# A change to a kernel

A Trainium2 kernel in raw Bass. Each change is traced through the code before it is run; then its result is given, and at the end why.

## The inputs

From the reference program:

~~~python
D_MODEL = 1024
BATCH = 1
SEQ = 1024
DEPTH = 1
DEC_BATCH = 8
DEC_SEQ = 4
PAST_LEN = 8192
PAGE_SIZE = 128
C_A = D_MODEL
C_B = (3 * D_MODEL) // 2
CONV_WIDTH = 31
CHUNK = 128
N_GROUPS = 8
GROUP_DIM = C_B // N_GROUPS
D_FF = 4 * D_MODEL
P_DIM = 256
D_IN = 2 * C_A + 2 * C_B + 2 * D_MODEL
EPS = 1e-6
kernel_name = "gated_conformer_gmlp_decoder_step"
_drawn_inputs = setup_inputs
def setup_inputs(seed: int = 0) -> dict:
    key = jax.random.key(seed)
    ks = jax.random.split(key, 32)
    def nrm(k, shape, scale):
        return (jax.random.normal(k, shape, dtype=jnp.float32) * scale).astype(jnp.float32)
    def gain(k, shape):
        return 1.0 + nrm(k, shape, 0.05)
    L = DEPTH
    return {
        "x_prompt": nrm(ks[0], (BATCH, SEQ, D_MODEL), 1.0),
        "x_sample": nrm(ks[1], (DEC_BATCH, DEC_SEQ, D_MODEL), 1.0),
        "state_conv": nrm(ks[2], (L, DEC_BATCH, CONV_WIDTH - 1, C_A), 0.5),
        "p_prompt": nrm(ks[3], (L, BATCH, SEQ, P_DIM), 1.0),
        "p_sample": nrm(ks[4], (L, DEC_BATCH, DEC_SEQ, P_DIM), 1.0),
        "g_mix": gain(ks[5], (L, D_MODEL)),
        "w_in": nrm(ks[6], (L, D_MODEL, D_IN), D_MODEL ** -0.5),
        "b_in": nrm(ks[7], (L, D_IN), 0.02),
        "conv_w": nrm(ks[8], (L, CONV_WIDTH, C_A), CONV_WIDTH ** -0.5),
        "conv_b": nrm(ks[9], (L, C_A), 0.02),
        "ln_a_g": gain(ks[10], (L, C_A)),
        "ln_a_b": nrm(ks[11], (L, C_A), 0.02),
        "w_a_out": nrm(ks[12], (L, C_A, D_MODEL), C_A ** -0.5),
        "ln_v_g": gain(ks[13], (L, C_B)),
        "ln_v_b": nrm(ks[14], (L, C_B), 0.02),
        "w_s": nrm(ks[15], (L, N_GROUPS, CHUNK, CHUNK), CHUNK ** -0.5),
        "b_s": 1.0 + nrm(ks[16], (L, N_GROUPS, CHUNK), 0.1),
        "w_b_out": nrm(ks[17], (L, C_B, D_MODEL), C_B ** -0.5),
        "w_o": nrm(ks[18], (L, D_MODEL, D_MODEL), D_MODEL ** -0.5),
        "g_ffn": gain(ks[19], (L, D_MODEL)),
        "w_ff1": nrm(ks[20], (L, D_MODEL, D_FF), D_MODEL ** -0.5),
        "w_ff2": nrm(ks[21], (L, D_FF, D_MODEL), D_FF ** -0.5),
        "g_ple": gain(ks[22], (L, D_MODEL)),
        "w_ple": nrm(ks[23], (L, P_DIM, D_MODEL), P_DIM ** -0.5),
        "w_ple_gate": nrm(ks[24], (L, D_MODEL, D_MODEL), D_MODEL ** -0.5),
        "b_ple_gate": nrm(ks[25], (L, D_MODEL), 0.02),
        "g_final": gain(ks[26], (D_MODEL,)),
    }
def setup_inputs(seed=0):
    import zlib
    import numpy as np
    out = dict(_drawn_inputs(seed))
    spreads = {}
    factors = {'conv_b': 4.678,
     'ln_a_g': 3.268,
     'ln_a_b': 8.0,
     'ln_v_b': 2.836,
     'g_ple': 27.215,
     'b_ple_gate': 64.0}
    for name, (base, spread) in spreads.items():
        noise = np.random.default_rng([zlib.crc32(name.encode()), seed]).standard_normal(out[name].shape)
        drawn = base * np.exp(spread * noise) if base else spread * noise
        out[name] = __import__('jax').numpy.asarray(drawn.astype(out[name].dtype))
    for name, factor in factors.items():
        out[name] = (out[name] * factor).astype(out[name].dtype)
    return out
~~~

## The kernel

This version passes the check below. Parts that the changes do not touch are left out, as marked.

~~~python
from contextlib import ExitStack
import concourse.bass as bass
from concourse import mybir
F32 = mybir.dt.float32
F32R = mybir.dt.float32r
ALU = mybir.AluOpType
ACT = mybir.ActivationFunctionType
AX_X = mybir.AxisListType.X
P = 128
D = 1024
C_B = 1536
D_FF = 4096
P_DIM = 256
SEQ = 1024
DEC_B, DEC_S = 8, 4
NS = DEC_B * DEC_S
T = SEQ + NS
CHUNK = 128
N_CHUNKS = SEQ // CHUNK
GROUPS = 8
TAPS = 31
HIST = TAPS - 1
EPS = 1e-6
KD = D // P
KB = C_B // P
KF = D_FF // P
KP = P_DIM // P
NC = 3
TC = T // NC
UNIT = 8
FG = 4
NG = KF // FG
B_LIN, B_GATE, B_U, B_V, B_GA, B_GB = 0, KD, 2 * KD, 2 * KD + KB, 2 * KD + 2 * KB, 3 * KD + 2 * KB
# ... lines 34 to 46 stand in the diff
    JOB[_name] = (_n0, _n1)
    _n0 += _a
    _n1 += _b
SPLIT = {}
_n = 0
for _name, _k in (("H1", KD), ("GB", KB), ("A", KD), ("M", KD), ("H2", KD), ("P", KP), ("F", KF), ("H3", KD)):
    SPLIT[_name] = _n
    _n += _k
W0 = {}
# ... lines 56 to 58 left out
    W0[_name] = _n
    _n += _k
N_UNITS = _n
Y_DVE = 5
NORM = {"norm1": 0, "var": 1, "norm2": 2, "norm3": 3, "norm4": 4}
def build(nc, io):
    ctx = ExitStack()
    with ctx:
        ROW = T * 4
        base = (nc.sbuf_base + 31) // 32 * 32
        def at(name, shape, dt, off):
            return nc.alloc_sbuf_tensor_at(name, shape, dt, offset=base + off)
        def rows(name, first, n, dt=F32):
# ... lines 72 to 77 stand in the diff
        conv_in = rows("conv_in", 26, 2)
        t0 = 28 * ROW
        glu = at("glu", [P, HIST + T + 2], F32, t0)
# ... lines 81 to 95 left out
        ws_raw = at("ws_raw", [P, 1, GROUPS * NS], F32, t0 + 47104)
# ... lines 97 to 105 left out
        mix = rows("mix", 0, KD)
        xc = rows("xc", 8, KD)
        ssq_b, sB_st, sq_b = rows("ssq_b", 41, 1), rows("sB_st", 42, 1), rows("sq_b", 43, 1)
        diag_b, rstd_b = rows("diag_b", 41, 1), rows("rstd_b", 43, 1)
# ... lines 110 to 126 stand in the diff
        w_hi = at("w_hi", [P, 2, UNIT * P], F32R, c0 + 8192)
        w_lo = at("w_lo", [P, 2, UNIT * P], F32R, c0 + 16384)
        c1 = c0 + 24576
        ones = at("ones", [P, P], F32, c1)
        ident = at("ident", [P, P], F32, c1 + 1024)
        cols = at("cols", [P, N_BIN + 8 * KD], F32, c1 + 512)
        taps = at("taps", [P, KD, 32], F32, t1 + 9728)
        tok = at("tok", [P, 2, 16], F32, c1 + 1600)
        diag = rows("diag", 26, 1)
# ... lines 136 to 141 left out
        G_MIX, G_FFN, G_PLE, G_FIN, LNA_G, LNA_B, B_PLE = (N_BIN + KD * n for n in range(7))
        ps = ctx.enter_context(nc.psum_tensor("ps", [P, 2, NC, 512], F32))
        pm = ctx.enter_context(nc.psum_tensor("pm", [P, 2, 512], F32))
        def scratch(name, n):
            return nc.dram_tensor(name, (n, P, T), F32, kind="Internal").ap()
        sA_d, sB_d, conv_d, u_d = scratch("sA_d", KD), scratch("sB_d", KD), scratch("conv_d", KD), scratch("u_d", KB)
        def sem(name):
            return ctx.enter_context(nc.semaphore(name))
        w_loaded = [sem("w_loaded0"), sem("w_loaded1")]
        w_hi_done = sem("w_hi_done")
        w_ready = sem("w_ready")
        w_passed = sem("w_passed")
        psum_ready = [sem("psum_ready0"), sem("psum_ready1")]
        psum_free = [sem("psum_free0"), sem("psum_free1")]
        x_loaded = [sem(f"x_loaded{i}") for i in range(4)]
        const_loaded = sem("const_loaded")
# ... lines 158 to 160 left out
        ws_zero, wm_masked, wm_split = sem("ws_zero"), sem("wm_masked"), sem("wm_split")
        ident_set = sem("ident_set")
        tok_ready, rms_ready, diag_ready = sem("tok_ready"), sem("rms_ready"), sem("diag_ready")
        rs_ready = sem("rs_ready")
        sq_done, ssq_done = sem("sq_done"), sem("ssq_done")
        val_ready = sem("val_ready")
        hi_ready, lo_ready = sem("hi_ready"), sem("lo_ready")
        glu_done, tap_set, conv_step = sem("glu_done"), sem("tap_set"), sem("conv_step")
# ... lines 169 to 175 left out
        pm_ready, pm_free = [sem("pm_ready0"), sem("pm_ready1")], [sem("pm_free0"), sem("pm_free1")]
        vtok_copied, ln_step = sem("vtok_copied"), sem("ln_step")
        vhi_done, vlo_done = sem("vhi_done"), sem("vlo_done")
        vout = sem("vout")
        u_back = [sem(f"u_back{i}") for i in range(3)]
# ... lines 181 to 186 stand in the diff
        x_done = sem("x_done")
        y_ready, y_pool, rstd_set, y_stored = sem("y_ready"), sem("y_pool"), sem("rstd_set"), sem("y_stored")
        block = ctx.enter_context(nc.Block())
        def pieces(ap):
            return ap.rearrange("p (c t) -> p c t", c=NC)
        def row(tile, k):
            if isinstance(k, int):
                return tile[:, k, :]
            return tile[:, bass.ds(k, 1), :].rearrange("p a t -> p (a t)")
        def drow(dram, k):
            if isinstance(k, int):
                return dram[k, :, :]
            return dram[bass.ds(k, 1), :, :].rearrange("a p t -> p (a t)")
        def col(first, k):
            if isinstance(k, int):
                return cols[:, first + k:first + k + 1]
            return cols[:, bass.ds(first + k, 1)]
        def bank(slot):
            return ps[:, slot, :, 0:TC]
        def ready(eng, stage_name, slot, n):
            eng.wait_ge(psum_ready[slot], JOB[stage_name][slot] + n + 1)
        @block.sync
        def _(sp):
# ... lines 210 to 214 left out
            with sp.Fori(1, N_UNITS // 2) as i:
                for s in range(2):
                    src = sp.snap(2 * i + s)
                    unit = io["weights"][bass.ds(src, 1)].rearrange("a p n -> p (a n)")
                    sp.wait_ge(w_ready, 2 * i + s - 1)
                    sp.dma_start(w_raw[:, s, :], unit).then_inc(w_loaded[s], 16)
            for k in range(Y_DVE):
                sp.wait_ge(y_ready, k + 1)
# ... lines 223 to 236 stand in the diff
                pool.wait_ge(w_hi_done, u + 1)
                pool.tensor_tensor(w_lo[:, s, :], w_raw[:, s, :], w_hi[:, s, :].bitcast(F32), ALU.subtract)\
# ... lines 239 to 244 stand in the diff
            pool.affine_select(out=m1, in_=m1, compare_op=ALU.is_ge, fill=0.0, base=0,
                               pattern=[[0, GROUPS], [1, CHUNK]], channel_multiplier=-1).then_inc(wm_masked, 1)
            pool.affine_select(out=m2, in_=m2, compare_op=ALU.is_ge, fill=0.0, base=0,
                               pattern=[[0, GROUPS], [1, NS]], channel_multiplier=-1).then_inc(wm_masked, 1)
            pool.wait_ge(wm_masked, 2)
            pool.tensor_copy(wm_hi[:, :, :], m1).then_inc(wm_split, 1)
            pool.tensor_copy(ws_hi[:, :, :], m2).then_inc(wm_split, 1)
# ... lines 252 to 258 stand in the diff
            for k in range(Y_DVE, KD):
                pool.wait_ge(xg_done, k - Y_DVE + 1)
                pool.tensor_tensor(y[:, k, :], x[:, k, :], rstd[:, 0, :], ALU.mult).then_inc(y_pool, 1)
# ... lines 262 to 268 stand in the diff
                    for c in range(NC):
                        last = pe.matmul(ps[:, slot, c, 0:TC], w[:, s, n * P:(n + 1) * P],
                                         a[:, k, c * TC:(c + 1) * TC],
                                         start=start and w is w_hi and a is hi, stop=stop and w is w_lo)
                        if first is None:
                            first = last
                return first, last
            def product(stage_name, slot, n, u, s, hi, lo, base_k, between=()):
                free(stage_name, slot, n)
                pe.wait_ge(w_ready, u + 1)
                for k in range(KD):
                    pe.wait_ge(lo_ready, base_k + k + 1)
                    first, last = tile_product(slot, s, k, hi, lo, k, k == 0, k == KD - 1)
                    if k == 0:
                        first.then_inc(w_passed, 1)
                    if k == KD - 1:
# ... lines 285 to 303 stand in the diff
                for c in range(NC):
# ... lines 305 to 333 stand in the diff
            with pe.Fori(0, KB // 2) as i:
                for j in range(2):
                    product("V", j, i, W0["V"] + 2 * i + j, j, h1_hi, h1_lo, SPLIT["H1"])
            mean_over_features("mean", conv_mean, conv_sum, 1 + KD)
            def transpose_group(n, g):
# ... lines 339 to 346 left out
                for q in range(4):
                    last = pe.transpose(pm[:, b, q * P:(q + 1) * P], v_chunk[:, 4 * g + q, :], ident[:, :])
# ... lines 349 to 379 left out
            for unit in range(KB):
                pe.wait_ge(w_ready, W0["B"] + unit + 1)
# ... lines 382 to 392 stand in the diff
                    if n == 0:
                        first.then_inc(w_passed, 1)
                    if k == KB - 1:
                        last.then_inc(psum_ready[m % 2], 1)
            with pe.Fori(0, KD // 2) as i:
                for j in range(2):
                    product("AO", j, i, W0["AO"] + 2 * i + j, j, a_hi, a_lo, SPLIT["A"])
# ... lines 400 to 436 stand in the diff
                    first, last = tile_product(m % 2, unit % 2, (m * KP + k) % UNIT, p_hi, p_lo, k, k == 0, k == KP - 1)
# ... lines 438 to 456 stand in the diff
                for b in range(DEC_B):
                    act.dma_start(m2[b * DEC_S:(b + 1) * DEC_S, :, b * DEC_S:(b + 1) * DEC_S],
                                  io["wsT"][0:DEC_S, :, 0:DEC_S]).then_inc(wm_loaded, 16)
# ... lines 460 to 494 stand in the diff
                    out = drow(dst, i if first else act.snap(i))
                    act.wait_ge(psum_free[s], JOB["A"][s] + 2 * i + 2 + s)
                    act.dma_start(out, gate_st[:, s, :]).then_inc(gate_stored[s], 16)
                if not first:
# ... lines 499 to 619 left out
            def staged(m, par, dram, dst, loaded, freed, count):
                src = drow(dram, m if isinstance(m, int) else act.snap(m))
                act.wait_ge(freed, count)
                act.dma_start(dst[:, par, :], src).then_inc(loaded[par], 16)
            for m in range(2):
                staged(m, m, sA_d, sA_st, sA_loaded, gated, KD + 1)
            def mixed_high(m):
                act.wait_ge(mix_done, m + 1)
                act.activation(row(m_hi, m), row(mix, m), ACT.Copy).then_inc(hi_ready, 1)
            with act.Fori(0, KD // 2 - 1) as i:
                for s in range(2):
                    mixed_high(2 * i + s)
# ... lines 632 to 661 stand in the diff
                    act.wait_ge(hi_ready, SPLIT["F"] + FG * g + j + 1)
            with act.Fori(0, NG) as g:
# ... lines 664 to 691 stand in the diff
                act.activation(sq_g[:, s, :], row(x, m), ACT.Square).then_inc(sq_done, 1)
            with act.Fori(0, KD // 2) as i:
# ... lines 694 to 699 left out
            for k in range(Y_DVE, KD):
                act.wait_ge(y_pool, k - Y_DVE + 1)
                act.dma_start(io["y"][k], y[:, k, :]).then_inc(y_stored, 16)
            act.wait_ge(y_stored, 16 * KD)
        @block.vector
        def _(dve):
# ... lines 706 to 724 stand in the diff
                dve.tensor_tensor(dst[:, 0, 0:SEQ].rearrange("p (c t) -> p c t", c=full),
                                  ident[:, :].unsqueeze(1).to_broadcast([P, full, P]),
# ... lines 727 to 739 stand in the diff
                        dve.scalar_tensor_tensor(out=val[:, s, :], in0=row(src, 2 * i + s), scalar=col(gain, 2 * i + s),
                                                 in1=rstd[:, 0, :], op0=ALU.mult, op1=ALU.mult).then_inc(val_ready, 1)
                    for s in range(2):
                        dve.wait_ge(hi_ready, SPLIT[name] + 2 * i + s + 1)
# ... lines 744 to 753 stand in the diff
            with dve.Fori(0, KD) as i:
                step = CONV_STEPS * i
                dve.tensor_copy(tap[:, :], taps[:, bass.ds(i, 1), :].rearrange("p a n -> p (a n)")).then_inc(tap_set, 1)
                dve.wait_ge(psum_free[1], JOB["A"][1] + 2 * i + 2)
# ... lines 758 to 874 left out
            def add_square(m):
                dve.wait_ge(sq_done, KD * NORM["var"] + m + 1)
                dve.wait_ge(ssq_done, 10 * NORM["var"] + 2 + m)
                dve.tensor_tensor(ssq_b[:, 0, :], ssq_b[:, 0, :], sq_b[:, 0, :], ALU.add).then_inc(ssq_done, 1)
            centre(0)
            with dve.Fori(1, KD) as m:
                centre(m)
# ... lines 882 to 888 stand in the diff
                dve.wait_ge(psum_free[s], JOB["B"][s] + n + 1 + s)
# ... lines 890 to 899 stand in the diff
                gate_b(m)
            with dve.Fori(0, KD) as k:
                dve.wait_ge(hi_ready, SPLIT["A"] + k + 1)
                dve.tensor_tensor(row(a_lo, k), row(xc, k), row(a_hi, k).bitcast(F32), ALU.subtract).then_inc(lo_ready, 1)
            with dve.Fori(0, KD // 2) as i:
                for s in range(2):
# ... lines 906 to 909 left out
                    dve.wait_ge(psum_free[s], JOB["AO"][s] + i + 1 + s)
                    dve.sem_inc(gated, 1)
                    dve.tensor_tensor(row(mix, m), row(mix, m), val[:, s, :], ALU.add).then_inc(mix_done, 1)
                    dve.wait_ge(hi_ready, SPLIT["M"] + m + 1)
# ... lines 914 to 947 stand in the diff
                    add_to_x(g, m)
            wide_low(NG - 1)
            dve.memset(ssq[:, 0, :], 0.0).then_inc(ssq_done, 2)
# ... lines 951 to 977 stand in the diff
def kernel(**inputs):
    import numpy as np
# ... lines 980 to 993 left out
    order = [b + m for m in range(KD) for b in (B_GATE, B_LIN, B_GA, B_GB)]
# ... lines 995 to 1021 left out
    io = {}
    arrays = {k: np.ascontiguousarray(v) for k, v in arrays.items()}
    for k, v in arrays.items():
        io[k] = nc.dram_tensor(k, v.shape, mybir.dt.from_np(v.dtype), kind="ExternalInput").ap()
    for k, shape in outs.items():
        io[k] = nc.dram_tensor(k, shape, F32, kind="ExternalOutput").ap()
# ... lines 1028 to 1035 left out
~~~

## The check

Each version is built for the chip and then run in the instruction-level simulator with its race detector on. The run must end, and the outputs must be finite and agree with the reference within bounds. A version can fail by a data race, a semaphore race, a deadlock, NaN or inf, wrong values, a read of memory that it has not written, or a refusal by the build. The simulator fills memory that was never written with NaN and refuses most reads of bytes that still belong to an earlier tile. The race detector takes semaphore waits and drains, with what follows from them, as order. Queue order serves between TensorE's matmuls and transposes, except in the row-tile case below; on another engine it does not order a compute instruction's write after an earlier compute instruction's read, whatever the distance. It also counts as data races, when nothing orders them, two engines on one PSUM bank and 32-partition quadrant, reads included; two matmuls from different row tiles of one tiling mode into one bank and quadrant; and two Pool instructions in which different Q7 cores both read or both write the same 16 partitions, the cores being counted from each operand's start partition. A wait on an engine's compute instruction covers its earlier compute instructions. Most reads of SBUF or PSUM bytes last written under another tensor's name are refused, padding included.

## Change 1, to the kernel above

~~~diff
--- before.py
+++ after.py
@@ -34,13 +34,11 @@
 N_BIN = 4 * KD + 2 * KB
 N_TOK = -(-T // P)
 STAGES = [
-    ("norm1", 2, 0), ("A", 2 * KD, 2 * KD), ("V", KB // 2, KB // 2), ("mean", 1, 0),
-    ("U", KB // 2, KB // 2), ("B", KD // 2 + 2, KD // 2), ("AO", KD // 2, KD // 2),
-    ("O", KD // 2, KD // 2), ("norm2", 2, 0), ("F", NG * (FG + KD) // 2, NG * (FG + KD) // 2),
-    ("PE", KD // 2 + 2, KD // 2), ("G", KD // 2, KD // 2), ("norm4", 2, 0),
+    ("A", 2 * KD, 2 * KD), ("V", KB // 2, KB // 2), ("mean", 1, 0),
+    ("U", KB // 2, KB // 2), ("B", KD // 2, KD // 2), ("AO", KD // 2, KD // 2),
+    ("O", KD // 2, KD // 2), ("F", NG * (FG + KD) // 2, NG * (FG + KD) // 2),
+    ("PE", KD // 2, KD // 2), ("G", KD // 2, KD // 2),
 ]
-STEPS_B, EVEN_B = (2, 4), {0: 0, 2: 1, 4: 3, 6: 5}
-STEPS_PE, EVEN_PE = (1, 3), {0: 0, 2: 2, 4: 4, 6: 5}
 JOB = {}
 _n0 = _n1 = 0
 for _name, _a, _b in STAGES:
@@ -72,6 +70,7 @@
             return at(name, [P, n, T], dt, first * ROW)
         h1_hi, h1_lo = rows("h1_hi", 0, KD, F32R), rows("h1_lo", 8, KD, F32R)
         x1 = rows("x1", 16, KD)
+        x1g_hi, x1g_lo = rows("x1g_hi", 28, KD, F32R), rows("x1g_lo", 36, KD, F32R)
         sig, lin = rows("sig", 16, 1), rows("lin", 17, 1)
         gate_st = rows("gate_st", 18, 2)
         vt = rows("vt", 16, KB)
@@ -110,17 +109,16 @@
         a_hi, a_lo = rows("a_hi", 16, KD, F32R), rows("a_lo", 28, KD, F32R)
         sA_st = rows("sA_st", 24, 2)
         m_hi, m_lo = rows("m_hi", 8, KD, F32R), rows("m_lo", 36, KD, F32R)
-        x_st = rows("x_st", 22, 2)
         rstd, ssq, val = rows("rstd", 24, 1), rows("ssq", 25, 1), rows("val", 26, 2)
         x = rows("x", 28, KD)
-        h2_hi, h2_lo = rows("h2_hi", 0, KD, F32R), rows("h2_lo", 8, KD, F32R)
-        f_hi, f_lo = rows("f_hi", 16, FG, F32R), rows("f_lo", 20, FG, F32R)
-        relu = rows("relu", 24, 1)
+        xg_hi, xg_lo = rows("xg_hi", 0, KD, F32R), rows("xg_lo", 16, KD, F32R)
+        f_hi, f_lo = rows("f_hi", 8, FG, F32R), rows("f_lo", 12, FG, F32R)
+        relu = rows("relu", 42, 1)
         p_raw = rows("p_raw", 36, KP)
         p_hi, p_lo = rows("p_hi", 38, KP, F32R), rows("p_lo", 40, KP, F32R)
-        pe_out = rows("pe_out", 16, KD)
-        h3_hi, h3_lo = rows("h3_hi", 0, KD, F32R), rows("h3_lo", 8, KD, F32R)
+        pe_out = rows("pe_out", 8, KD)
         sq_g = rows("sq_g", 36, 2)
+        z_g = rows("z_g", 42, 2)
         y = rows("y", 0, KD)
         c0 = 44 * ROW
         w_raw = at("w_raw", [P, 2, UNIT * P], F32, c0)
@@ -181,6 +179,9 @@
         xc_loaded, xc_done = sem("xc_loaded"), sem("xc_done")
         sB_loaded = sem("sB_loaded")
         sA_loaded, x_back = [sem("sA_loaded0"), sem("sA_loaded1")], [sem("x_back0"), sem("x_back1")]
+        norm_ready, norm_free = sem("norm_ready"), sem("norm_free")
+        x1g_hi_done, x1g_lo_done, scaled = sem("x1g_hi_done"), sem("x1g_lo_done"), sem("scaled")
+        relu_done, z_ready = sem("relu_done"), sem("z_ready")
         norm_y, silu_done, gated, mix_done = sem("norm_y"), sem("silu_done"), sem("gated"), sem("mix_done")
         v_normed, xg_done = sem("v_normed"), sem("xg_done")
         sq_f, p_loaded, sg_done, g_mul = sem("sq_f"), sem("p_loaded"), sem("sg_done"), sem("g_mul")
@@ -223,14 +224,13 @@
                 sp.dma_start(io["y"][k], y[:, k, :]).then_inc(y_stored, 16)
         @block.gpsimd
         def _(pool):
-            pool.memset(ws_raw[:, 0, 0:GROUPS * NS], 0.0).then_inc(ws_zero, 1)
             pool.memset(ident[:, :], 0.0).then_inc(ident_set, 1)
             pool.wait_ge(ident_set, 1)
             pool.affine_select(out=ident[:, :], in_=ident[:, :], compare_op=ALU.not_equal, fill=1.0, base=0,
                                pattern=[[-1, P]], channel_multiplier=1).then_inc(ident_set, 1)
             def split(s, n, u):
                 pool.wait_ge(w_loaded[s], 16 * n)
-                if not isinstance(u, int):
+                if not isinstance(u, int) or u > 1:
                     pool.wait_ge(w_passed, u)
                     pool.tensor_tensor(w_col[:, :], w_raw[:, s, 0:1], w_raw[:, s, 1:2], ALU.add)
                 pool.tensor_copy(w_hi[:, s, :], w_raw[:, s, :]).then_inc(w_hi_done, 1)
@@ -239,6 +239,11 @@
                     .then_inc(w_ready, 1)
             for s in range(2):
                 split(s, 1, s)
+            ready(pool, "A", 0, 0)
+            ready(pool, "A", 1, 0)
+            pool.memset(ws_raw[:, 0, 0:GROUPS * NS], 0.0).then_inc(ws_zero, 1)
+            for s in range(2):
+                split(s, 2, 2 + s)
             pool.wait_ge(wm_loaded, 16 * (1 + DEC_B))
             m1 = wm_raw[:, 0, 0:GROUPS * CHUNK].rearrange("p (g t) -> p g t", g=GROUPS)
             m2 = ws_raw[:, 0, 0:GROUPS * NS].rearrange("p (g t) -> p g t", g=GROUPS)
@@ -252,7 +257,7 @@
             pool.wait_ge(wm_split, 2)
             pool.tensor_tensor(wm_lo[:, :, :], m1, wm_hi[:, :, :].bitcast(F32), ALU.subtract).then_inc(wm_split, 1)
             pool.tensor_tensor(ws_lo[:, :, :], m2, ws_hi[:, :, :].bitcast(F32), ALU.subtract).then_inc(wm_split, 1)
-            with pool.Fori(1, N_UNITS // 2) as i:
+            with pool.Fori(2, N_UNITS // 2) as i:
                 for s in range(2):
                     split(s, i + 1, 2 * i + s)
             pool.wait_ge(rstd_set, 1)
@@ -262,7 +267,8 @@
         @block.tensor
         def _(pe):
             def free(stage_name, slot, n):
-                pe.wait_ge(psum_free[slot], JOB[stage_name][slot] + n + slot)
+                if JOB[stage_name][slot] + slot or not isinstance(n, int) or n:
+                    pe.wait_ge(psum_free[slot], JOB[stage_name][slot] + n + slot)
             def tile_product(slot, s, n, hi, lo, k, start, stop):
                 first = last = None
                 for w, a in ((w_hi, hi), (w_hi, lo), (w_lo, hi)):
@@ -285,19 +291,22 @@
                         last.then_inc(psum_ready[slot], 1)
                     if k in between:
                         between[k]()
-            def first_pair(stage_name, u, hi, lo, base_k):
-                for s in range(2):
-                    free(stage_name, s, 0)
-                for k in range(KD):
-                    pe.wait_ge(lo_ready, base_k + k + 1)
-                    for s in range(2):
-                        if k == 0:
-                            pe.wait_ge(w_ready, u + s + 1)
-                        first, last = tile_product(s, s, k, hi, lo, k, k == 0, k == KD - 1)
-                        if (k, s) in ((0, 0), (KD - 1, 1)):
-                            first.then_inc(w_passed, 1)
-                        if k == KD - 1:
-                            last.then_inc(psum_ready[s], 1)
+            def pair(stage_name, n, u, hi, lo, lag, made, base_k, between=()):
+                order = []
+                for k in range(KD + lag):
+                    order += [(0, k)] * (k < KD) + [(1, k - lag)] * (k >= lag)
+                for at_step, (s, k) in enumerate(order):
+                    if k == 0:
+                        free(stage_name, s, n)
+                        pe.wait_ge(w_ready, u + s + 1)
+                    pe.wait_ge(made, base_k + k + 1)
+                    first, last = tile_product(s, s, k, hi, lo, k, k == 0, k == KD - 1)
+                    if at_step == 0 or order[at_step - 1] == (0, KD - 1):
+                        first.then_inc(w_passed, 1)
+                    if k == KD - 1:
+                        last.then_inc(psum_ready[s], 1)
+                    if (s, k) in between:
+                        between[s, k]()
             def mean_over_features(stage_name, src, count_sem, count):
                 free(stage_name, 0, 0)
                 pe.wait_ge(count_sem, count)
@@ -305,29 +314,26 @@
                     last = pe.matmul(ps[:, 0, c, 0:TC], ones[:, :], src[:, 0, c * TC:(c + 1) * TC],
                                      start=True, stop=True)
                 last.then_inc(psum_ready[0], 1)
-            def token_means(stage_name, n, norm, src):
-                if JOB[stage_name][0] + n:
-                    free(stage_name, 0, n)
-                pe.wait_ge(ssq_done, 10 * (NORM[norm] + 1))
+            def token_means(norm, src):
+                n = NORM[norm]
+                if n:
+                    pe.wait_ge(norm_free, 4 * n)
+                pe.wait_ge(ssq_done, 10 * (n + 1))
                 for c in range(N_TOK):
                     t = min(c * P, T - P)
-                    last = pe.matmul(ps[:, 0, 0, c:c + 1], src[:, 0, t:t + P], ones[:, 0:1], start=True, stop=True)
-                last.then_inc(psum_ready[0], 1)
-            def spread(stage_name, n, norm, src):
-                free(stage_name, 0, n)
-                pe.wait_ge(diag_ready, 2 * (NORM[norm] + 1))
-                for c in range(NC):
-                    last = pe.matmul(ps[:, 0, c, 0:TC], ones[:, :], src[:, 0, c * TC:(c + 1) * TC],
-                                     start=True, stop=True)
-                last.then_inc(psum_ready[0], 1)
-            def inverse_rms(stage_name, src):
-                token_means(stage_name, 0, stage_name, src)
-                spread(stage_name, 1, stage_name, diag)
+                    last = pe.matmul(pm[:, 0, c:c + 1], src[:, 0, t:t + P], ones[:, 0:1], start=True, stop=True)
+                last.then_inc(norm_ready, 1)
+            def spread(norm, src):
+                n = NORM[norm]
+                pe.wait_ge(diag_ready, 2 * (n + 1))
+                for j, (b, t, w) in enumerate(NORM_PIECES):
+                    if b == 0:
+                        pe.wait_ge(norm_free, 4 * n + 1 + j // 2)
+                    pe.matmul(pm[:, b, 0:w], ones[:, :], src[:, 0, t:t + w], start=True, stop=True).then_inc(norm_ready, 1)
             pe.wait_ge(ones_set, 1)
-            inverse_rms("norm1", ssq)
-            first_pair("A", W0["A"], h1_hi, h1_lo, SPLIT["H1"])
-            for j in (2, 3):
-                product("A", j % 2, 1, W0["A"] + j, j % 2, h1_hi, h1_lo, SPLIT["H1"])
+            pair("A", 0, W0["A"], x1g_hi, x1g_lo, 1, x1g_lo_done, 0, {(0, KD - 1): lambda: token_means("norm1", ssq)})
+            spread("norm1", diag)
+            pair("A", 1, W0["A"] + 2, h1_hi, h1_lo, 4, lo_ready, SPLIT["H1"])
             with pe.Fori(1, KD) as i:
                 for j in range(4):
                     product("A", j % 2, 2 * i + j // 2, W0["A"] + 4 * i + j, j % 2, h1_hi, h1_lo, SPLIT["H1"])
@@ -382,11 +388,11 @@
                 for n in range(UNIT):
                     m, k = divmod(unit * UNIT + n, KB)
                     if k == 0 and m == 4:
-                        token_means("B", STEPS_B[0], "var", ssq_b)
+                        token_means("var", ssq_b)
                     if k == 0 and m == 6:
-                        spread("B", STEPS_B[1], "var", diag_b)
+                        spread("var", diag_b)
                     if k == 0:
-                        free("B", m % 2, m // 2 if m % 2 else EVEN_B[m])
+                        free("B", m % 2, m // 2)
                     if m == 0:
                         pe.wait_ge(lo_ready, SPLIT["GB"] + k + 1)
                     first, last = tile_product(m % 2, unit % 2, n, gb_hi, gb_lo, k, k == 0, k == KB - 1)
@@ -400,37 +406,36 @@
             with pe.Fori(0, KD // 2) as i:
                 for j in range(2):
                     product("O", j, i, W0["O"] + 2 * i + j, j, m_hi, m_lo, SPLIT["M"])
-            inverse_rms("norm2", ssq)
-            def mixer_group(g, pair_done):
+            def mixer_group(g, between=({}, {})):
                 per = (FG + KD) // 2
-                for j in range(2 if pair_done else 0, FG):
-                    product("F", j % 2, per * g + j // 2, W0["F"] + 8 * g + j, j % 2, h2_hi, h2_lo, SPLIT["H2"])
-                for pair in range(KD // 2):
-                    pe.wait_ge(w_ready, W0["F"] + 8 * g + FG + pair + 1)
-                    if pair == 0:
+                for j in range(FG):
+                    product("F", j % 2, per * g + j // 2, W0["F"] + 8 * g + j, j % 2, xg_hi, xg_lo, SPLIT["H2"],
+                            between[j] if j < 2 else {})
+                for unit in range(KD // 2):
+                    pe.wait_ge(w_ready, W0["F"] + 8 * g + FG + unit + 1)
+                    if unit == 0:
                         order = [(k, m) for k in range(FG) for m in range(2)]
                     else:
                         order = [(k, m) for m in range(2) for k in range(FG)]
                     for k, m in order:
                         if k == 0:
-                            free("F", m, per * g + FG // 2 + pair)
+                            free("F", m, per * g + FG // 2 + unit)
                         pe.wait_ge(lo_ready, SPLIT["F"] + FG * g + k + 1)
-                        first, last = tile_product(m, pair % 2, m * FG + k, f_hi, f_lo, k, k == 0, k == FG - 1)
+                        first, last = tile_product(m, unit % 2, m * FG + k, f_hi, f_lo, k, k == 0, k == FG - 1)
                         if (k, m) == (0, 0):
                             first.then_inc(w_passed, 1)
                         if k == FG - 1:
                             last.then_inc(psum_ready[m], 1)
-            first_pair("F", W0["F"], h2_hi, h2_lo, SPLIT["H2"])
-            mixer_group(0, True)
+            mixer_group(0, ({KD - 2: lambda: token_means("norm2", ssq)}, {KD // 2: lambda: spread("norm2", diag)}))
             with pe.Fori(1, NG) as g:
-                mixer_group(g, False)
+                mixer_group(g)
             for m in range(KD):
                 unit = m * KP // UNIT
                 if m == 2:
-                    token_means("PE", STEPS_PE[0], "norm3", ssq)
+                    token_means("norm3", ssq)
                 if m == 4:
-                    spread("PE", STEPS_PE[1], "norm3", diag)
-                free("PE", m % 2, m // 2 if m % 2 else EVEN_PE[m])
+                    spread("norm3", diag)
+                free("PE", m % 2, m // 2)
                 pe.wait_ge(w_ready, W0["PE"] + unit + 1)
                 for k in range(KP):
                     pe.wait_ge(lo_ready, SPLIT["P"] + k + 1)
@@ -438,19 +443,19 @@
                     if (m * KP + k) % UNIT == 0:
                         first.then_inc(w_passed, 1)
                 last.then_inc(psum_ready[m % 2], 1)
-            first_pair("G", W0["G"], h3_hi, h3_lo, SPLIT["H3"])
-            with pe.Fori(1, KD // 2) as i:
+            with pe.Fori(0, KD // 2) as i:
                 for j in range(2):
-                    product("G", j, i, W0["G"] + 2 * i + j, j, h3_hi, h3_lo, SPLIT["H3"])
-            inverse_rms("norm4", ssq)
+                    product("G", j, i, W0["G"] + 2 * i + j, j, xg_hi, xg_lo, SPLIT["H3"])
+            token_means("norm4", ssq)
+            spread("norm4", diag)
         @block.scalar
         def _(act):
+            act.dma_start(cols[:, 0:N_BIN + 7 * KD], io["cols"]).then_inc(const_loaded, 16)
             for i in (1, 3):
                 act.dma_start(x1[:, 2 * i:2 * i + 2, :], io["xT"][2 * i:2 * i + 2].rearrange("k p t -> p k t"))\
                     .then_inc(x_loaded[i], 16)
-            act.dma_start(cols[:, 0:N_BIN + 7 * KD], io["cols"]).then_inc(const_loaded, 16)
-            act.wait_ge(ws_zero, 1)
             def load_tables():
+                act.wait_ge(ws_zero, 1)
                 act.dma_start(taps[:, :, :], io["taps"]).then_inc(tab_loaded, 16)
                 act.dma_start(wm_raw[:, 0, 0:GROUPS * CHUNK], io["wsT"].rearrange("s g t -> s (g t)")).then_inc(wm_loaded, 16)
                 m2 = ws_raw[:, 0, 0:GROUPS * NS].rearrange("p (g t) -> p g t", g=GROUPS)
@@ -460,35 +465,38 @@
                 act.dma_start(hist[:, :, 0:HIST], io["state"]).then_inc(tab_loaded, 16)
                 act.dma_start(lnv_g[:, :], io["lnv_g"].partition_broadcast(P)).then_inc(tab_loaded, 16)
                 act.dma_start(lnv_b[:, :], io["lnv_b"].partition_broadcast(P)).then_inc(tab_loaded, 16)
-            def squares(norm, src, dst):
-                with act.Fori(0, KD // 2) as i:
-                    for s in range(2):
-                        k = 2 * i + s
-                        act.wait_ge(ssq_done, 10 * NORM[norm] + k + 1)
-                        act.activation(dst[:, s, :], row(src, k), ACT.Square).then_inc(sq_done, 1)
-            def high_parts(name, n, src, dst, base_val):
-                with act.Fori(0, n // 2) as i:
-                    for s in range(2):
-                        act.wait_ge(val_ready, base_val + 2 * i + s + 1)
-                        act.activation(row(dst, 2 * i + s), src[:, s, :], ACT.Copy).then_inc(hi_ready, 1)
             def root(norm):
                 act.wait_ge(tok_ready, NORM[norm] + 1)
                 act.activation(tok[:, 1, 0:N_TOK], tok[:, 0, 0:N_TOK], ACT.Sqrt, scale=float(D * D)).then_inc(rms_ready, 1)
+            act.wait_ge(const_loaded, 16)
             for k in range(KD):
                 if k % 2 == 0:
                     act.wait_ge(x_loaded[k // 2], 16)
                 act.wait_ge(ssq_done, k + 1)
                 act.activation(val[:, k % 2, :], x1[:, k, :], ACT.Square).then_inc(sq_done, 1)
+                act.activation(x1g_hi[:, k, :], x1[:, k, :], ACT.Copy, scale=col(G_MIX, k)).then_inc(x1g_hi_done, 1)
             root("norm1")
             load_tables()
-            high_parts("H1", KD, val, h1_hi, 0)
-            act.wait_ge(const_loaded, 16)
+            def h1_high(k):
+                act.wait_ge(val_ready, k + 1)
+                act.activation(h1_hi[:, k, :], val[:, k % 2, :], ACT.Copy).then_inc(hi_ready, 1)
             def glu_and_gates(i, first):
-                act.wait_ge(glu_done, i + 1)
-                ready(act, "A", 0, 2 * i)
+                if first:
+                    h1_high(0)
+                    h1_high(1)
+                    act.wait_ge(scaled, 1)
+                else:
+                    act.wait_ge(glu_done, i + 1)
+                    ready(act, "A", 0, 2 * i)
                 act.activation(pieces(sig[:, 0, :]), bank(0), ACT.Sigmoid, bias=col(B_GATE, i)).then_inc(psum_free[0], 1)
-                ready(act, "A", 1, 2 * i)
+                if first:
+                    act.wait_ge(scaled, 2)
+                else:
+                    ready(act, "A", 1, 2 * i)
                 act.activation(pieces(lin[:, 0, :]), bank(1), ACT.Identity, bias=col(B_LIN, i)).then_inc(psum_free[1], 1)
+                if first:
+                    for k in range(2, KD):
+                        h1_high(k)
                 for s, (bias, dst) in enumerate(((B_GA, sA_d), (B_GB, sB_d))):
                     ready(act, "A", s, 2 * i + 1)
                     act.activation(pieces(gate_st[:, s, :]), bank(s), ACT.Sigmoid, bias=col(bias, i)).then_inc(psum_free[s], 1)
@@ -632,30 +640,32 @@
                     staged(2 * i + s + 2, s, sA_d, sA_st, sA_loaded, gated, KD + 2 + 2 * i + s)
             for m in (KD - 2, KD - 1):
                 mixed_high(m)
-            def x_square(m, s):
+            ready(act, "AO", 1, KD // 2 - 1)
+            for m in range(2):
+                act.dma_start(x[:, m, :], io["xT"][m]).then_inc(x_back[m], 16)
+            def square_and_high(norm, name, gain, k, s, src):
+                act.wait_ge(ssq_done, 10 * NORM[norm] + k + 1)
+                act.activation(val[:, s, :], src, ACT.Square).then_inc(sq_done, 1)
+                act.activation(row(xg_hi, k), src, ACT.Copy, scale=col(gain, k)).then_inc(hi_ready, 1)
+            def x_sum_done(m, s):
                 act.wait_ge(x_done, m + 2)
-                act.wait_ge(ssq_done, 10 * NORM["norm2"] + m + 1)
-                act.activation(val[:, s, :], row(x, m), ACT.Square).then_inc(sq_done, 1)
-            for m in range(2):
-                staged(m, m, io["xT"], x_st, x_back, x_done, 1)
+                square_and_high("norm2", "H2", G_FFN, m, s, row(x, m))
             with act.Fori(0, KD // 2 - 1) as i:
                 for s in range(2):
-                    x_square(2 * i + s, s)
-                    staged(2 * i + s + 2, s, io["xT"], x_st, x_back, x_done, 2 * i + s + 2)
+                    m = 2 * i + s
+                    src, dst = drow(io["xT"], act.snap(m + 2)), row(x, act.snap(m + 2))
+                    x_sum_done(m, s)
+                    act.dma_start(dst, src).then_inc(x_back[s], 16)
             for m in (KD - 2, KD - 1):
-                x_square(m, m % 2)
+                x_sum_done(m, m % 2)
+            root("norm2")
             act.dma_start(p_raw[:, :, :], io["pT"].rearrange("k p t -> p k t")).then_inc(p_loaded, 16)
-            root("norm2")
-            high_parts("H2", KD, val, h2_hi, KD + KB)
             act.wait_ge(p_loaded, 16)
             for k in range(KP):
                 act.activation(p_hi[:, k, :], p_raw[:, k, :], ACT.Copy).then_inc(hi_ready, 1)
             def wide_tiles(g):
-                per = (FG + KD) // 2
                 for j in range(FG):
-                    ready(act, "F", j % 2, per * g + j // 2)
-                    act.activation(pieces(relu[:, 0, :]), bank(j % 2), ACT.Relu).then_inc(psum_free[j % 2], 1)
-                    act.wait_ge(psum_free[j % 2], JOB["F"][j % 2] + per * g + j // 2 + 1 + j % 2)
+                    act.wait_ge(relu_done, FG * g + j + 1)
                     act.wait_ge(lo_ready, SPLIT["F"] + FG * g + j - 1)
                     act.activation(f_hi[:, j, :], relu[:, 0, :], ACT.Square).then_inc(sq_f, 1)
                     act.activation(val[:, j % 2, :], relu[:, 0, :], ACT.Square).then_inc(hi_ready, 1)
@@ -664,28 +674,16 @@
                 wide_tiles(g)
             for m in range(KD):
                 act.wait_ge(psum_free[m % 2], JOB["PE"][m % 2] + m % 2 - KD // 2 + m // 2 + 1)
-                act.wait_ge(ssq_done, 10 * NORM["norm3"] + m + 1)
-                act.activation(val[:, m % 2, :], x[:, m, :], ACT.Square).then_inc(sq_done, 1)
-            def embedding_out(m):
-                ready(act, "PE", m % 2, m // 2 if m % 2 else EVEN_PE[m])
+                square_and_high("norm3", "H3", G_PLE, m, m % 2, x[:, m, :])
+            for m in range(KD):
+                ready(act, "PE", m % 2, m // 2)
                 act.activation(pieces(pe_out[:, m, :]), bank(m % 2), ACT.Identity).then_inc(psum_free[m % 2], 1)
-            def h3_high(k):
-                act.wait_ge(val_ready, KD + KB + KD + k + 1)
-                act.activation(h3_hi[:, k, :], val[:, k % 2, :], ACT.Copy).then_inc(hi_ready, 1)
-            embedding_out(0)
-            embedding_out(1)
-            root("norm3")
-            for m in (2, 3, 4):
-                embedding_out(m)
-            for k in range(3):
-                h3_high(k)
-                embedding_out(5 + k)
-            for k in range(3, KD):
-                h3_high(k)
+                if m == 1:
+                    root("norm3")
             def gate(m, s, i):
-                ready(act, "G", s, i)
+                act.wait_ge(z_ready, m + 1)
                 act.wait_ge(g_mul, m + 1)
-                act.activation(pieces(val[:, s, :]), bank(s), ACT.Sigmoid, bias=col(B_PLE, m)).then_inc(psum_free[s], 1)
+                act.activation(val[:, s, :], z_g[:, s, :], ACT.Sigmoid, bias=col(B_PLE, m)).then_inc(sg_done, 1)
             def y_square(m, s):
                 act.wait_ge(x_done, 1 + KD + m + 1)
                 act.wait_ge(ssq_done, 10 * NORM["norm4"] + m + 1)
@@ -706,19 +704,11 @@
             dve.memset(ones[:, :], 1.0 / D).then_inc(ones_set, 1)
             dve.sem_inc(psum_free[1], 1)
             dve.sem_inc(conv_stored, 16)
-            def sum_rows(norm, src):
-                dve.memset(ssq[:, 0, :], 0.0).then_inc(ssq_done, 2)
-                b = 10 * NORM[norm]
-                with dve.Fori(0, KD // 2) as i:
-                    for s in range(2):
-                        dve.wait_ge(sq_done, KD * NORM[norm] + 2 * i + s + 1)
-                        dve.wait_ge(ssq_done, b + 2 + 2 * i + s)
-                        dve.tensor_tensor(ssq[:, 0, :], ssq[:, 0, :], src[:, s, :], ALU.add).then_inc(ssq_done, 1)
-            def token_diagonals(stage_name, job, norm, dst):
+            def token_diagonals(norm, dst):
                 n = NORM[norm]
-                ready(dve, stage_name, 0, job)
-                dve.tensor_scalar(tok[:, 0, 0:N_TOK], ps[:, 0, 0, 0:N_TOK], EPS, None, ALU.add).then_inc(psum_free[0], 1)
-                dve.wait_ge(psum_free[0], JOB[stage_name][0] + job + 1)
+                dve.wait_ge(norm_ready, 4 * n + 1)
+                dve.tensor_scalar(tok[:, 0, 0:N_TOK], pm[:, 0, 0:N_TOK], EPS, None, ALU.add).then_inc(norm_free, 1)
+                dve.wait_ge(norm_free, 4 * n + 1)
                 dve.reciprocal(tok[:, 0, 0:N_TOK], tok[:, 0, 0:N_TOK]).then_inc(tok_ready, 1)
                 dve.wait_ge(rms_ready, n + 1)
                 full = SEQ // P
@@ -727,13 +717,20 @@
                                   tok[:, 1, 0:full].unsqueeze(2).to_broadcast([P, full, P]), ALU.mult).then_inc(diag_ready, 1)
                 dve.tensor_scalar(dst[:, 0, SEQ:T], ident[:, P - NS:P], tok[:, 1, full:full + 1], None, ALU.mult)\
                     .then_inc(diag_ready, 1)
-            def spread_out(stage_name, job, dst):
-                ready(dve, stage_name, 0, job)
-                dve.tensor_copy(pieces(dst[:, 0, :]), bank(0)).then_inc(psum_free[0], 1)
-                dve.wait_ge(psum_free[0], JOB[stage_name][0] + job + 1)
-            def inverse_root(stage_name, dst):
-                token_diagonals(stage_name, 0, stage_name, diag)
-                spread_out(stage_name, 1, dst)
+            def spread_out(norm, dst):
+                n = NORM[norm]
+                for j, (b, t, w) in enumerate(NORM_PIECES):
+                    dve.wait_ge(norm_ready, 4 * n + 2 + j)
+                    dve.tensor_copy(dst[:, 0, t:t + w], pm[:, b, 0:w]).then_inc(norm_free, 1)
+                dve.wait_ge(norm_free, 4 * n + 4)
+            def add_row(norm, k, src):
+                dve.wait_ge(sq_done, KD * NORM[norm] + k + 1)
+                dve.wait_ge(ssq_done, 10 * NORM[norm] + 2 + k)
+                dve.tensor_tensor(ssq[:, 0, :], ssq[:, 0, :], src, ALU.add).then_inc(ssq_done, 1)
+            def gain_low(name, gain, k):
+                dve.wait_ge(hi_ready, SPLIT[name] + k + 1)
+                dve.scalar_tensor_tensor(out=row(xg_lo, k), in0=row(x, k), scalar=col(gain, k), in1=row(xg_hi, k).bitcast(F32),
+                                         op0=ALU.mult, op1=ALU.subtract).then_inc(lo_ready, 1)
             def normalise(name, src, gain, lo, hi, base_val):
                 with dve.Fori(0, KD // 2) as i:
                     for s in range(2):
@@ -744,10 +741,20 @@
                         dve.tensor_tensor(row(lo, 2 * i + s), val[:, s, :], row(hi, 2 * i + s).bitcast(F32),
                                           ALU.subtract).then_inc(lo_ready, 1)
                     dve.wait_ge(lo_ready, SPLIT[name] + 2 * i + 2)
-            sum_rows("norm1", val)
+            dve.memset(ssq[:, 0, :], 0.0).then_inc(ssq_done, 2)
+            dve.wait_ge(const_loaded, 16)
+            for k in range(KD):
+                add_row("norm1", k, val[:, k % 2, :])
+                dve.wait_ge(x1g_hi_done, k + 1)
+                dve.scalar_tensor_tensor(out=x1g_lo[:, k, :], in0=x1[:, k, :], scalar=col(G_MIX, k),
+                                         in1=x1g_hi[:, k, :].bitcast(F32), op0=ALU.mult, op1=ALU.subtract)\
+                    .then_inc(x1g_lo_done, 1)
             dve.wait_ge(ident_set, 2)
-            inverse_root("norm1", rstd)
-            dve.wait_ge(const_loaded, 16)
+            token_diagonals("norm1", diag)
+            spread_out("norm1", rstd)
+            for s in range(2):
+                ready(dve, "A", s, 0)
+                dve.tensor_tensor(bank(s), bank(s), pieces(rstd[:, 0, :]), ALU.mult).then_inc(scaled, 1)
             normalise("H1", x1, G_MIX, h1_lo, h1_hi, 0)
             dve.memset(glu[:, 0:HIST], 0.0).then_inc(glu_done, 1)
             dve.wait_ge(tab_loaded, 64)
@@ -882,7 +889,7 @@
                 add_square(m - 1)
             add_square(KD - 1)
             def gate_b(m):
-                s, n = m % 2, (m // 2 if m % 2 else EVEN_B[m])
+                s, n = m % 2, m // 2
                 ready(dve, "B", s, n)
                 dve.wait_ge(sB_loaded, 16 * (m + 1))
                 dve.tensor_tensor(pieces(mix[:, m, :]), bank(s), pieces(sB_st[:, 0, :]), ALU.mult).then_inc(psum_free[s], 1)
@@ -890,10 +897,10 @@
                 dve.sem_inc(gated, 1)
             for m in range(4):
                 gate_b(m)
-            token_diagonals("B", STEPS_B[0], "var", diag_b)
+            token_diagonals("var", diag_b)
             for m in range(4, 6):
                 gate_b(m)
-            spread_out("B", STEPS_B[1], rstd_b)
+            spread_out("var", rstd_b)
             with dve.Fori(0, KD) as k:
                 dve.tensor_tensor(row(xc, k), row(xc, k), rstd_b[:, 0, :], ALU.mult).then_inc(norm_y, 1)
             for m in range(6, 8):
@@ -914,34 +921,38 @@
                     dve.tensor_tensor(row(m_lo, m), row(mix, m), row(m_hi, m).bitcast(F32), ALU.subtract).then_inc(lo_ready, 1)
             dve.wait_ge(lo_ready, SPLIT["M"] + KD)
             dve.sem_inc(x_done, 1)
-            def add_row(norm, k, s, src):
-                dve.wait_ge(sq_done, KD * NORM[norm] + k + 1)
-                dve.wait_ge(ssq_done, 10 * NORM[norm] + 2 + k)
-                dve.tensor_tensor(ssq[:, 0, :], ssq[:, 0, :], src[:, s, :], ALU.add).then_inc(ssq_done, 1)
             dve.memset(ssq[:, 0, :], 0.0).then_inc(ssq_done, 2)
             with dve.Fori(0, KD // 2) as i:
                 for s in range(2):
                     m = 2 * i + s
                     ready(dve, "O", s, i)
                     dve.wait_ge(x_back[s], 16 * (i + 1))
-                    dve.tensor_tensor(pieces(row(x, m)), bank(s), pieces(x_st[:, s, :]), ALU.add).then_inc(psum_free[s], 1)
+                    dve.tensor_tensor(pieces(row(x, m)), bank(s), pieces(row(x, m)), ALU.add).then_inc(psum_free[s], 1)
                     dve.wait_ge(psum_free[s], JOB["O"][s] + i + 1 + s)
                     dve.sem_inc(x_done, 1)
-                    add_row("norm2", m, s, val)
-            inverse_root("norm2", rstd)
-            normalise("H2", x, G_FFN, h2_lo, h2_hi, 0)
-            for k in range(KP):
-                dve.wait_ge(hi_ready, SPLIT["P"] + k + 1)
-                dve.tensor_tensor(p_lo[:, k, :], p_raw[:, k, :], p_hi[:, k, :].bitcast(F32), ALU.subtract).then_inc(lo_ready, 1)
+                    add_row("norm2", m, val[:, s, :])
+                    gain_low("H2", G_FFN, m)
+            token_diagonals("norm2", diag)
+            spread_out("norm2", rstd)
             per = (FG + KD) // 2
             def wide_low(g):
                 for j in range(FG):
+                    ready(dve, "F", j % 2, per * g + j // 2)
+                    dve.scalar_tensor_tensor(out=pieces(relu[:, 0, :]), in0=bank(j % 2), scalar=0.0, in1=pieces(rstd[:, 0, :]),
+                                             op0=ALU.max, op1=ALU.mult).then_inc(psum_free[j % 2], 1)
+                    dve.wait_ge(psum_free[j % 2], JOB["F"][j % 2] + per * g + j // 2 + 1 + j % 2)
+                    dve.sem_inc(relu_done, 1)
                     dve.wait_ge(hi_ready, SPLIT["F"] + FG * g + j + 1)
                     dve.tensor_tensor(f_lo[:, j, :], val[:, j % 2, :], f_hi[:, j, :].bitcast(F32), ALU.subtract)\
                         .then_inc(lo_ready, 1)
             def add_to_x(g, m):
                 ready(dve, "F", m % 2, per * g + (FG + m) // 2)
                 dve.tensor_tensor(pieces(x[:, m, :]), bank(m % 2), pieces(x[:, m, :]), ALU.add).then_inc(psum_free[m % 2], 1)
+            def embedding_low():
+                for k in range(KP):
+                    dve.wait_ge(hi_ready, SPLIT["P"] + k + 1)
+                    dve.tensor_tensor(p_lo[:, k, :], p_raw[:, k, :], p_hi[:, k, :].bitcast(F32), ALU.subtract).then_inc(lo_ready, 1)
+            embedding_low()
             with dve.Fori(0, NG - 1) as g:
                 wide_low(g)
                 for m in range(KD):
@@ -951,27 +962,34 @@
             for m in range(KD):
                 add_to_x(NG - 1, m)
                 if m:
-                    add_row("norm3", m - 1, (m - 1) % 2, val)
-            add_row("norm3", KD - 1, (KD - 1) % 2, val)
-            token_diagonals("PE", STEPS_PE[0], "norm3", diag)
-            spread_out("PE", STEPS_PE[1], rstd)
-            normalise("H3", x, G_PLE, h3_lo, h3_hi, 0)
+                    add_row("norm3", m - 1, val[:, (m - 1) % 2, :])
+                    gain_low("H3", G_PLE, m - 1)
+            add_row("norm3", KD - 1, val[:, (KD - 1) % 2, :])
+            gain_low("H3", G_PLE, KD - 1)
+            token_diagonals("norm3", diag)
+            spread_out("norm3", rstd)
             dve.sem_inc(g_mul, 2)
             dve.memset(ssq[:, 0, :], 0.0).then_inc(ssq_done, 2)
             with dve.Fori(0, KD // 2) as i:
                 for s in range(2):
                     m = 2 * i + s
+                    ready(dve, "G", s, i)
+                    dve.tensor_tensor(pieces(z_g[:, s, :]), bank(s), pieces(rstd[:, 0, :]), ALU.mult).then_inc(psum_free[s], 1)
                     dve.wait_ge(psum_free[s], JOB["G"][s] + i + 1 + s)
+                    dve.sem_inc(z_ready, 1)
+                    dve.wait_ge(sg_done, m + 1)
                     dve.tensor_tensor(row(pe_out, m), row(pe_out, m), val[:, s, :], ALU.mult).then_inc(g_mul, 1)
                     dve.wait_ge(g_mul, m + 3)
                     dve.tensor_tensor(row(x, m), row(x, m), row(pe_out, m), ALU.add).then_inc(x_done, 1)
-                    add_row("norm4", m, s, sq_g)
-            inverse_root("norm4", rstd)
+                    add_row("norm4", m, sq_g[:, s, :])
+            token_diagonals("norm4", diag)
+            spread_out("norm4", rstd)
             dve.sem_inc(rstd_set, 1)
             for k in range(Y_DVE):
                 dve.scalar_tensor_tensor(out=y[:, k, :], in0=x[:, k, :], scalar=col(G_FIN, k), in1=rstd[:, 0, :],
                                          op0=ALU.mult, op1=ALU.mult).then_inc(y_ready, 1)
 LN_STEPS = 9
+NORM_PIECES = ((0, 0, 512), (1, 512, 512), (0, 1024, T - 1024))
 CONV_STEPS = 2 + TAPS + DEC_S + 1
 PM0_END = 4 * (N_CHUNKS + 1)
 PM1_END = 3 * (N_CHUNKS + 1)
~~~

### Trace

1. The diff, in order.
 - STAGES drops its norm jobs; B and PE become KD//2 per slot.
 - Tiles: x1g_hi/lo on rows 28-43, xg_hi 0-7, xg_lo 16-23, f 8-15, relu 42, pe_out 8-15, z_g 42-43; x_st goes.
 - Semaphores: norm_ready, norm_free, x1g_hi_done, x1g_lo_done, scaled, relu_done, z_ready.
 - Pool: the ws_raw memset moves behind stage A's first jobs; units 2 and 3 are split before the masks.
 - PE: `pair` replaces `first_pair`; the norms use `pm`.
 - ACT: gain-scaled high parts, x loaded in place, sigmoid from z_g.
 - DVE: rstd is applied after the matmul, in A, F and G.

2. Memory, first stage. ROW is 4224 bytes. x1g_lo ends at row 44, which is c0, so no space is added. ws_raw starts at t0+47104, in row 39, inside x1g_lo. Can the memset or a table DMA land on x1g while PE reads it? Pool does `ready(pool, "A", 0, 0)` and `ready(pool, "A", 1, 0)`, that is psum_ready of 1 in both slots, then the memset raises ws_zero, and `load_tables` waits for it. PE completes matmuls in order, and it waited x1g_lo_done, which covers ACT's high parts and DVE's lows. Closed. DVE's glu memset follows its own ready waits on both slots.

3. Weights in the first pairs. With lag 1 the order runs (0,0),(0,1),(1,0)...(0,7),(1,6),(1,7). w_passed rises at step 0 and at (1,6), giving 2 once unit 0 is fully read; split 2 waits 2. Split 3 waits 3, which is step 0 of the second pair, after all of unit 1. With lag 4 the second rise is at (1,3), right after (0,7): 4, which split 4 needs. Is there a cycle? Step (0,0) of pair 2 needs w_ready 3 (split 2), psum_free[0] of 1 (sig) and lo_ready 1. Split 3 follows that step, and (1,0) comes four steps later with w_ready 4. No cycle.

4. Startup order on ACT. root("norm1") needs tok_ready, hence token_means, called after (0,7), hence ssq_done 10, which DVE reaches with no need of the tables. load_tables then needs ws_zero, which needs the pair to end at (1,7); nothing there waits on ACT. Next h1_high(0), h1_high(1), sig after scaled 1, lin after scaled 2. DVE scales both slots before `normalise`, so this moves. sig is row 16 = x1[0] and lin is row 17 = x1[1]; h1_high(1) waited val_ready 2, past DVE's reads of both. gate_st (x1[2], x1[3]) follows h1_high(7). PE's free on slot 0, n=0 is skipped; on slot 1 it waits 1, which `dve.sem_inc(psum_free[1], 1)` gives.

5. Norms in pm. Per norm, norm_ready gains 1+3 and norm_free gains 1+3. For n=2: token_means waits norm_free 8; DVE waits norm_ready 9 and raises norm_free to 9; spread piece 0 waits 9; piece 1 uses bank 1; piece 2 is back in bank 0 and waits 10, DVE's copy of piece 0. DVE's copies wait 10, 11, 12. The final `dve.wait_ge(norm_free, 4 * n + 4)` settles rstd. Each piece is at most 512 fp32, one bank. The Trainium skill says `first_mm` clears bits and not data, so the nine single-column results survive in one bank. Does var meet stale readers of pm from the transposes? PE has waited every GB lo_ready at m=0, which follows the gating chain; the deciding lines of those readers are left out, so this closes only on that dependency.

6. diag is row 26, also val[0]. In norm2 and norm3 diag is written after the last add_row: DVE waits norm_ready, and PE waited the full ssq_done. val[0] is rewritten by ACT only after relu_done or z_ready, both after spread_out, which waited PE's reads of diag.

7. Stage O. `ready(act, "AO", 1, KD // 2 - 1)` is AO's last job, so DMAs into x rows 28 on no longer meet a_lo reads. xg_hi covers mix; ACT waits x_done 2, after DVE's `wait_ge(lo_ready, SPLIT["M"] + KD)`. xg_lo covers a_hi, read by PE before O's first psum_ready. x_back[s] for m+2 is issued after x_done m+2, so DVE has consumed the previous count. val: k=2 waits ssq_done 23, add_row 0. In gain_low, hi_ready follows ACT's wait on x_done, so x is settled.

8. Stage F. Relu then times rstd is equivalent because rstd is positive. For j=0 DVE writes relu (row 42, formerly m_lo, last read in O), waits its own psum_free, raises relu_done; ACT makes f_hi and val and raises hi_ready; DVE subtracts. relu for j=1 is written after hi_ready from j=0, which covers both squares. val[0] at j=2 waits lo_ready F+1, f_lo 0. Middle group g=4: f_hi is rewritten after psum_ready of that group's product, after PE's group 3. lo_ready order is H2 8, then P 2, then F, as SPLIT lists.
 token_means at k=6 of j=0 and spread at k=4 of j=1 need only DVE and ACT work of stage O. Job j=2 wants psum_free from DVE, which comes after spread_out. No cycle.

9. Stages PE and G. At m=2 PE gives token means; ACT does all eight squares, embeddings 0 and 1, then root; spread at m=4 follows. H3's gain_low writes xg_lo after the last group's outputs are ready. pe_out over f rows follows PE's first PE job. z_g[s] is rewritten two trips later, after DVE waited sg_done for the earlier trip. For m=2 ACT waits g_mul 3, the multiply of m=0.
 Suspicion: gate(1) now waits z_ready 2, which DVE raises only after add_row 0, which needs y_square(0). If ACT ran both gates before the squares, it would hang. That loop's body is left out, so it cannot be settled directly; six lines must hold the loop, gate, y_square, root and the xg_done loop, which fits gate then y_square per s.

10. Operands. Each DVE op has at most one PSUM input: `bank(s)` with rstd in SBUF, and fp32 in-place PSUM writes are legal. ACT reads slot 0 only after DVE has scaled both slots, since h1_high(1) waited val_ready 2; the two slots are also different banks. Copy takes a column scale that the Trainium skill gives as a `[128,1]` operand; cols is waited for with const_loaded on both ACT and DVE. high_parts, squares and sum_rows are removed; their printed uses go too.

11. Forecast: no printed line yields a fault. The riskiest new access is the tables and ws_raw over x1g rows, closed by the two `ready(pool, "A", ...)` waits before ws_zero. The residual risk is the unseen gate loop order and unseen readers of pm. A pass is expected.

Verdict before the run: it passes the check (chance of passing: 77 in 100).

### Result

The version passed the check.

## Why change 1 passed

A near version failed with a semaphore race:

~~~text
SemaphoreRace: DVE (I-7182) waits for semaphore $162 x_back >= 16, which can be met by Activation (I-5533) (incremented it to 16) and also by Activation (I-5536) (incremented it to 64): on hardware the wait may pass after either.
~~~

From that version to this one:

~~~diff
--- before.py
+++ after.py
@@ -179,5 +179,5 @@
         xc_loaded, xc_done = sem("xc_loaded"), sem("xc_done")
         sB_loaded = sem("sB_loaded")
-        sA_loaded, x_back = [sem("sA_loaded0"), sem("sA_loaded1")], sem("x_back")
+        sA_loaded, x_back = [sem("sA_loaded0"), sem("sA_loaded1")], [sem("x_back0"), sem("x_back1")]
         norm_ready, norm_free = sem("norm_ready"), sem("norm_free")
         x1g_hi_done, x1g_lo_done, scaled = sem("x1g_hi_done"), sem("x1g_lo_done"), sem("scaled")
@@ -642,14 +642,21 @@
                 mixed_high(m)
             ready(act, "AO", 1, KD // 2 - 1)
-            for i in range(KD // 2):
-                act.dma_start(x[:, 2 * i:2 * i + 2, :], io["xT"][2 * i:2 * i + 2].rearrange("k p t -> p k t")).then_inc(x_back, 16)
+            for m in range(2):
+                act.dma_start(x[:, m, :], io["xT"][m]).then_inc(x_back[m], 16)
             def square_and_high(norm, name, gain, k, s, src):
                 act.wait_ge(ssq_done, 10 * NORM[norm] + k + 1)
                 act.activation(val[:, s, :], src, ACT.Square).then_inc(sq_done, 1)
                 act.activation(row(xg_hi, k), src, ACT.Copy, scale=col(gain, k)).then_inc(hi_ready, 1)
-            with act.Fori(0, KD // 2) as i:
-                for s in range(2):
-                    act.wait_ge(x_done, 2 * i + s + 2)
-                    square_and_high("norm2", "H2", G_FFN, 2 * i + s, s, row(x, 2 * i + s))
+            def x_sum_done(m, s):
+                act.wait_ge(x_done, m + 2)
+                square_and_high("norm2", "H2", G_FFN, m, s, row(x, m))
+            with act.Fori(0, KD // 2 - 1) as i:
+                for s in range(2):
+                    m = 2 * i + s
+                    src, dst = drow(io["xT"], act.snap(m + 2)), row(x, act.snap(m + 2))
+                    x_sum_done(m, s)
+                    act.dma_start(dst, src).then_inc(x_back[s], 16)
+            for m in (KD - 2, KD - 1):
+                x_sum_done(m, m % 2)
             root("norm2")
             act.dma_start(p_raw[:, :, :], io["pT"].rearrange("k p t -> p k t")).then_inc(p_loaded, 16)
@@ -920,5 +927,5 @@
                     m = 2 * i + s
                     ready(dve, "O", s, i)
-                    dve.wait_ge(x_back, 16 * (i + 1))
+                    dve.wait_ge(x_back[s], 16 * (i + 1))
                     dve.tensor_tensor(pieces(row(x, m)), bank(s), pieces(row(x, m)), ALU.add).then_inc(psum_free[s], 1)
                     dve.wait_ge(psum_free[s], JOB["O"][s] + i + 1 + s)
~~~

The place where it could most easily have broken is the reload of x in stage O. The change drops x_st and DMAs each row straight into x, so DVE's wait must prove that exactly that row has landed.

The near version issued four two-row DMAs, all with `.then_inc(x_back, 16)`, with no wait between them. DVE's `dve.wait_ge(x_back, 16 * (i + 1))` could then be met by increments of different DMAs. The message names this: the wait for 16 can be met by I-5533 and also by I-5536, which takes the count to 64. The Trainium skill's DMA page gives the rule: two DMAs in flight sharing one semaphore can fill each other's count, and each in-flight slot needs its own.

The passing version has x_back0 and x_back1. Rows 0 and 1 go to different semaphores. The DMA for row m+2 follows `act.wait_ge(x_done, m + 2)`. DVE raises x_done to m+2 only after its x_back[s] wait for row m and its sum, whose psum_free it waits for. For m=0 the count is 16 and already consumed before row 2 can add to 32. So each semaphore has one DMA in flight.

On a chip. No chip run of this version is shown, and a pass in the simulator leaves that open.

The trace in hindsight. The forecast was right. Step 7 decided it: "x_back[s] for m+2 is issued after x_done m+2, so DVE has consumed the previous count" is the ordering the near version lacked, though the step does not mention the split into two semaphores or the shared-count hazard. Its numbers hold: ssq_done 23 for k=2 is 20+2+1. Step 3's w_passed counts and step 5's norm_free values 8, 9 and 10 recount correctly. One count in step 3 is off: with lag 4 the second pair runs (0,0) to (0,4) before (1,0), so (1,0) comes five steps after (0,0), not four. Its conclusion that there is no cycle stands. Step 5 rested on left-out pm readers, and step 9 on the left-out gate loop, where it guessed gate then y_square per s; the pass shows neither fails in the simulator. Step 11 named the tables over x1g as riskiest.

To carry over. When a change moves DMA loads straight into their final rows, check that each completion semaphore has at most one DMA in flight when a wait on a partial count must identify which transfer landed.
